# A change to a kernel

A Trainium2 kernel in raw Bass. Each change is traced through the code before it is run; then its result is given, and at the end why.

## The inputs

From the reference program:

~~~python
D_MODEL = 1024
BATCH = 1
SEQ = 512
DEPTH = 1
D_MIX = D_MODEL
GLA_HEADS = 4
GLA_DV = D_MIX // 2 // GLA_HEADS
GLA_DK = GLA_DV // 2
GLA_LOWRANK = 16
GLA_TAU = 16.0
GLA_CHUNK = 64
SWA_HEADS = 8
SWA_KV_HEADS = 2
SWA_HD = (D_MIX - GLA_HEADS * GLA_DV) // SWA_HEADS
SWA_WINDOW = 128
D_FF = 2816
CONV_K = 3
EPS = 1e-6
GLA_Q = GLA_HEADS * GLA_DK
GLA_K = GLA_HEADS * GLA_DK
GLA_V = GLA_HEADS * GLA_DV
GLA_R = GLA_HEADS * GLA_DV
SWA_Q = SWA_HEADS * SWA_HD
SWA_K = SWA_KV_HEADS * SWA_HD
SWA_V = SWA_KV_HEADS * SWA_HD
SPLITS = (GLA_Q, GLA_K, GLA_V, GLA_R, GLA_LOWRANK, SWA_Q, SWA_K, SWA_V)
P_IN = sum(SPLITS)
DEPTH_2 = 2
HEAD_DIM = 64
FOX_HEADS = 8
NSA_HEADS = 8
NSA_KV_GROUPS = 2
NSA_GROUP_SIZE = NSA_HEADS // NSA_KV_GROUPS
CMP_BLOCK = 32
CMP_STRIDE = 16
SLC_BLOCK = 64
N_SELECT = 16
WINDOW = 512
Q_BLOCK = 128
POOL_WINDOWS = (2, 4, 8, 16)
POOL_GROUP = D_MODEL // len(POOL_WINDOWS)
FFN_HIDDEN = -(-8 * D_MODEL // (3 * 256)) * 256
RMS_EPS = 1e-6
BIG = 1e30
def setup_inputs(seed=0):
    out = dict(first_inputs(seed))
    for name, value in second_inputs(seed + 1).items():
        if name != "x":
            out[name + "_2"] = value
    return out
def setup_inputs(seed=0):
    import zlib
    import numpy as np
    out = dict(_drawn_inputs(seed))
    spreads = {}
    factors = {'b_alpha': 2.935,
     'gla_norm': 5.276,
     'q_norm': 8.0,
     'k_norm': 8.0,
     'sinks': 33.816,
     'ffn_norm': 3.578,
     'conv_b': 3.412,
     'nsa_cmp_pe_2': 6.157,
     'pool_scale_2': 3.695}
    for name, (base, spread) in spreads.items():
        noise = np.random.default_rng([zlib.crc32(name.encode()), seed]).standard_normal(out[name].shape)
        drawn = base * np.exp(spread * noise) if base else spread * noise
        out[name] = __import__('jax').numpy.asarray(drawn.astype(out[name].dtype))
    for name, factor in factors.items():
        out[name] = (out[name] * factor).astype(out[name].dtype)
    return out
~~~

## The kernel

This version passes the check below. Parts that the changes do not touch are left out, as marked.

~~~python
import numpy as np
import concourse.bass as bass
from concourse import mybir
from contextlib import ExitStack
P = 128
S = 512
D = 1024
KD = D // P
FF = 2816
KF = FF // P
WU = 8
EPS = 1e-6
HD = 64
# ... lines 14 to 25 left out
FIRST, COUNT, ORDER = {}, {}, [p[0] for p in PHASES]
_n = 0
for _name, _c in PHASES:
    FIRST[_name], COUNT[_name] = _n, _c
# ... lines 30 to 42 left out
FLOW = [("norm", 0), ("gemm", "in_a"), ("mix_a", 0), ("gemm", "out_a"), ("norm", 1), ("gemm", "up_a"),
        ("gemm", "down_a"), ("norm", 2), ("gemm", "in_b"), ("mix_b", 0), ("gemm", "out_b"), ("post", 3),
# ... lines 45 to 49 left out
IN_HALVES = ["down_b0", "down_b1"]
HALF_BASE = {"down_b0": 0, "down_b1": 3}
KEPT = {FIRST[_p] + u: u - END_UNIT - 1 for _p in IN_HALVES for u in range(END_UNIT + 1, COUNT[_p] - 1)}
KEPT_AFTER = {FIRST[_p] + u: FIRST[_p] for _p in IN_HALVES for u in range(END_UNIT + 1, COUNT[_p] - 1)}
# ... lines 54 to 59 stand in the diff
RAMP = [4, 8]
SUMMED = [0, 4, 8]
FED = {4: "up_b0", 8: "up_b1"}
AHEAD = 3
# ... lines 64 to 70 left out
AHEAD_OF = {1: "up_a", 2: "in_b"}
# ... lines 72 to 80 left out
def build(nc, xT, vecs, conv, sinks, w_alpha2, pe, cmp_w1, cmp_w2, weights, yT, flow=FLOW):
# ... lines 82 to 87 left out
    with ctx:
        def sb(name, shape, dt=f32, where=ctx):
            return where.enter_context(nc.sbuf_tensor(name, shape, dt))
# ... lines 91 to 123 left out
        ma = ExitStack()
# ... lines 125 to 132 left out
        oh = sb("oh", [P, KD * S], f32r, ma)
        ol = sb("ol", [P, KD * S], f32r, ma)
        za = sb("za", [P, 15 * S], f32, ma)
        eb = sb("eb", [P, 2 * S], f32, ma)
        segm = sb("segm", [P, S], f32, ma)
        gvT = sb("gvT", [P, 4 * S], f32, ma)
        svT = sb("svT", [P, S], f32, ma)
        state = sb("state", [P, 2, NCH, P], f32, ma)
        blk64 = sb("blk64", [P, P], f32, ma)
        cmask = sb("cmask", [P, P], f32, ma)
# ... lines 143 to 149 stand in the diff
        fcA = sb("fcA", [P, 32], f32, ma)
        pT = sb("pT", [P, 2, 2, 2, P], f32, ma)
        rst2 = sb("rst2", [P, 2, S], f32, ma)
        ma.close()
# ... lines 154 to 167 left out
        pB = sb("pB", [P, 5, S], f32, mb)
# ... lines 169 to 201 left out
        ps = ctx.enter_context(nc.psum_tensor("ps", [P, 8, S], f32))
        raw_ready = [sem(f"raw_ready{i}") for i in range(RAW)]
        hi_done, lo_done, unit_done = sem("hi_done"), sem("lo_done"), sem("unit_done")
        down_done = sem("down_done")
        evac = {p: sem(f"evac_{p}") for p in names}
# ... lines 207 to 209 left out
        hid = {k: sem("hidden_" + k) for k in ("tap2", "tap1", "tap0", "silu", "prod", "ahi", "alo")}
# ... lines 211 to 219 left out
        ld_x, ld_gain, ld_vec, ld_cmp = [sem(f"ld_x{m}") for m in range(KD)], sem("ld_gain"), sem("ld_vec"), sem("ld_cmp")
# ... lines 221 to 223 left out
            "svT", "svT_c", "nsq", "nms", "nln", "nrstd", "nq", "bias", "zero", "logit", "logit_b", "lsig",
            "decay", "rest", "eb", "enb", "ed", "qe", "ke", "kd", "kdT_c", "masked", "gvT_c", "st", "oc",
            "misc", "s", "m", "p", "rec", "scaled", "t", "tc", "pv", "sig", "og", "ohi", "olo")}
# ... lines 227 to 233 stand in the diff
                "band", "gscale", "mcopy", "z", "zc_act", "zc_dve", "mean")}
            SWAP = {k: sem("swap_" + k) for k in ("ks", "kw", "fk0", "fk1")}
        BANK_MS = 4
# ... lines 237 to 242 left out
        RSTD_OF = {"in_a": 0, "up_a": 1, "in_b": 2, "up_b0": 4, "pool": 6, "up_b1": 8}
# ... lines 244 to 259 left out
        else:
            final_sem, final_count = evac[names[-1]], 8
        mix_unit = FIRST["in_b"]
        def units(eng, first, last, peel, step):
            for u in range(first, min(peel, last)):
                step(u, 0)
            first = max(first, peel)
# ... lines 267 to 290 left out
        def raw_of(n):
            return raw[n % RAW][:, :].rearrange("p (k c) -> p k c", c=S // 2) if n == POOL_1 else raw[n % RAW][:, :]
        def whigh(n):
            if n == 2:
                return oh[:, 0:WU * P]
            if n == OUT_2:
                return ahi[:, 3 * S:5 * S]
            if n == POOL_1:
                return map_pieces(alo, 8)
            if n in KEPT:
                return hhi[:, KEPT[n] * WU * P:KEPT[n] * WU * P + WU * P]
            return ahi[:, (16 + 2 * EXTRA[n]) * S:(18 + 2 * EXTRA[n]) * S] if n in EXTRA else whi[n % SPL][:, :]
# ... lines 303 to 313 left out
        ZSK, ZSV, ZLR, ZGK, ZGQ, ZGV, ZGR = 0, 1, 2, 3, 5, 7, 11
# ... lines 315 to 363 left out
        UNITS_B = ["gt", "kc", "vc", "ks", "vs", "q0", "kw", "vw"]
        for t in range(4):
            UNITS_B += [f"{k}{t}" for k in ("fv", "fq", "fk")] + ([f"q{t + 1}"] if t < 3 else [])
        UNIT = {name: u for u, name in enumerate(UNITS_B)}
        SOURCE = {"gt": 0, "q": 1, "kc": 5, "vc": 6, "ks": 7, "vs": 8, "kw": 9, "vw": 10}
# ... lines 369 to 372 left out
        def zrow(name):
            return tile(zb, SLOT[name])
# ... lines 375 to 430 left out
        FILLS = []
# ... lines 432 to 452 left out
        def _(sp):
# ... lines 454 to 459 left out
            def head_pair(t, n):
                first, c = SOURCE["q"] + 2 * (t % 2), HD * (t // 2)
# ... lines 462 to 466 left out
            for p in names:
                n0 = FIRST[p]
                def load(u, i, p=p, n0=n0):
                    n = n0 + u
                    if n >= RAW:
                        sp.wait_ge(lo_done, n - RAW + 1 + 4 * i)
# ... lines 473 to 479 left out
                    for (name, h), after in SWAPS if p in ("in_b", "out_b") else []:
# ... lines 481 to 494 left out
                    c = m * S + HALVES[half].start
                    sp.dma_start(yT[:, c:c + S // 2], x[:, c:c + S // 2]).then_inc(stored, 16)
            sp.wait_ge(stored, 2 * 16 * KD)
# ... lines 498 to 504 stand in the diff
                n_filled[0] += 1
                ins.then_inc(filled, 1)
                pool.wait_ge(filled, n_filled[0])
            def select(out, pattern, base, chan, op, value):
                return pool.affine_select(out=out, in_=out, compare_op=op, fill=value, base=base,
                                          pattern=pattern, channel_multiplier=chan)
            fill(pool.memset(ones[:, :], 1.0 / D))
            fill(pool.memset(epsc[:, :], EPS))
# ... lines 513 to 518 stand in the diff
            fill(pool.memset(segm[:, :].rearrange("p (n c) -> p n c", c=CHUNK)[:, :, 0:1], 0.0))
            fill(pool.memset(cmask[:, :], 1.0))
            fill(select(cmask[:, :], [[1, P]], 0, -1, ALU.is_ge, 0.0))
            fill(select(cmask[:, CHUNK:P], [[0, P - CHUNK]], -CHUNK, 1, ALU.is_ge, 0.0))
            fill(pool.memset(blk64[:, :], 1.0 / HD))
            fill(select(blk64[:, 0:HD], [[0, HD]], HD - 1, -1, ALU.is_ge, 0.0))
            fill(select(blk64[:, HD:P], [[0, HD]], -HD, 1, ALU.is_ge, 0.0))
            fill(pool.iota(distA[:, :], [[-1, 2 * P]], P, 1, allow_small_or_imprecise_dtypes=True))
            fill(select(distA[:, :], [[-1, 2 * P]], P, 1, ALU.is_ge, BIG))
            select(distA[:, :], [[1, 2 * P]], -1, -1, ALU.is_ge, BIG).then_inc(const_a, 1)
            if "in_a" in names:
# ... lines 530 to 536 left out
            if has_b:
# ... lines 538 to 562 left out
                pool.wait_ge(B["gate"], 3)
                for k in range(STEPS_B):
# ... lines 565 to 575 left out
                    for t in range(4):
                        if k == nsa_at(t) + 1:
                            pool.wait_ge(B["cmp"], 5 * t + 1)
                            pool.tensor_tensor(pg, pg, over_keys(cst[:, 0:8]), ALU.subtract).then_inc(B["cmp_pool"], 1)
# ... lines 580 to 582 left out
                    if k == NPAIR - 3:
# ... lines 584 to 586 left out
                        pool.tensor_copy(whigh(OUT_2), raw[OUT_2 % RAW][:, :]).then_inc(hi_done, 1)
                    if k == NPAIR - 1:
                        pool.wait_ge(hi_done, OUT_2 + 1)
                        pool.wait_ge(lo_done, OUT_2)
                        pool.tensor_tensor(wlow(OUT_2), raw[OUT_2 % RAW][:, :], whigh(OUT_2).bitcast(f32), ALU.subtract
                                           ).then_inc(lo_done, 1)
                    last_unit = [COUNT["in_b"] - 1] if k == NPAIR - 5 else []
                    for u in [u for u in finished_at("in_b", k - 1) if u < COUNT["in_b"] - 1] + last_unit if k else []:
                        n = mix_unit + u + 2
                        pool.wait_ge(hi_done, n + 1)
                        pool.wait_ge(lo_done, n)
                        pool.tensor_tensor(wlo[n % SPL][:, :], raw[n % RAW][:, :], whi[n % SPL][:, :].bitcast(f32),
                                           ALU.subtract).then_inc(lo_done, 1)
            def lower(e):
# ... lines 601 to 606 left out
                pool.tensor_copy(whigh(n), raw[n % RAW][:, :]).then_inc(hi_done, 1)
                pool.wait_ge(hi_done, n + 1)
                pool.wait_ge(lo_done, n)
                pool.tensor_tensor(wlow(n), raw[n % RAW][:, :], whigh(n).bitcast(f32), ALU.subtract).then_inc(lo_done, 1)
# ... lines 611 to 617 left out
            if "pool" in names:
# ... lines 619 to 626 left out
                pool.tensor_tensor(band[:, :, 0:P], band[:, :, 0:P],
                                   ident[:, :].rearrange("p (a t) -> p a t", a=1).broadcast_to([P, 2 * NPOOL, P]),
                                   ALU.subtract).then_inc(B["band"], 1)
                n = FIRST["pool"] + 3
                pool.wait_ge(hi_done, n + 1)
                pool.wait_ge(lo_done, n)
                pool.tensor_tensor(wlow(n), raw[n % RAW][:, :], whigh(n).bitcast(f32), ALU.subtract).then_inc(lo_done, 1)
# ... lines 634 to 642 left out
        def _(act):
            def split_hi(n, i):
# ... lines 645 to 663 left out
                act.activation(whigh(n), raw_of(n), ACT.Copy).then_inc(hi_done, 1)
# ... lines 665 to 682 left out
            def normalized(p, m, bank, scale):
                if p in XMODE:
                    act.wait_ge(evac[p], m + 1)
# ... lines 686 to 689 left out
                if p in XMODE:
                    act.activation(tile(hhi, m), tile(x, m), ACT.Copy, scale=col(GAIN[NEXT[p]], m)).then_inc(h_hi, 1)
                if m == KD - 1 and p in LAST_IN_HALVES:
                    for half in HALVES:
                        act.activation(sq[:, m % 2, half], ps[:, bank, half], ACT.Square, scale=scale).then_inc(sq_ready, 1)
                else:
                    act.activation(sq[:, m % 2, :], src, ACT.Square, scale=scale).then_inc(sq_ready, 1)
                if p not in XMODE and not (p == "pool" and m < DVE_COPIES):
                    act.activation(tile(mt, m), ps[:, bank, :], ACT.Copy).then_inc(evac[p], 1)
            def hidden(p, u, i):
# ... lines 700 to 703 left out
                if p == "up_a":
                    for s in range(2):
                        c = f + s * KF
                        act.wait_ge(evac[p], u + s + 4 * i)
# ... lines 708 to 712 left out
                else:
                    act.wait_ge(evac[p], u + 4 * i)
                    act.activation(sil[:, :], pre[:, 0, :], ACT.Silu).then_inc(k["silu"], 1)
                act.wait_ge(k["prod"], done + 1)
                act.activation(tile(ahi, f + fi), gated[:, :], ACT.Copy).then_inc(k["ahi"], 1)
            def gemm(p):
                n0, count = FIRST[p], ALONE.get(p, COUNT[p])
                if p[:2] == "up":
                    act.preload_act_table(ACT.Silu)
                if p[:4] == "down":
                    act.preload_act_table_set(LN_EXP)
                def step(u, i):
# ... lines 725 to 730 stand in the diff
                        evacuate(p, u, 0)
                    first = 5
                if n0 == 0 or p in AHEAD_OF.values():
                    evacuate(p, 0, 0)
                    first = 3
                if p in IN_HALVES:
                    units(act, first, END_UNIT + 3, count, step)
# ... lines 738 to 742 left out
                units(act, first, count, max(peel_of(p), first), step)
# ... lines 744 to 756 left out
            def half_row(p, m, half):
# ... lines 758 to 765 left out
                act.activation(half_tile(mt, m, half), src, ACT.Copy).then_inc(evac[p], 1)
# ... lines 767 to 810 left out
            def z_out(half, g):
                act.wait_ge(rcol_ready, half + 1)
                act.wait_ge(*map_done(half, g))
                for b in range(2 * half, 2 * half + ACT_Z[half, g]):
                    act.activation(zt[:, b, g * GW:g * GW + GW], ps[:, Z_BANK[g][half], (b % 2) * GW:(b % 2) * GW + GW],
                                   ACT.Copy, scale=rcol[:, b:b + 1]).then_inc(B["zc_act"], 1)
# ... lines 817 to 986 left out
            def mix_b():
# ... lines 988 to 1027 left out
                for g in range(2):
                    act.activation(gluv[HD:P, g, :, 0:NCMP], ps[HD:P, 3, g * NCMP:g * NCMP + NCMP]
                                   .rearrange("p (a n) -> p a n", a=1).broadcast_to([HD, NB, NCMP]),
                                   ACT.Gelu_apprx_tanh).then_inc(B["gelu"], 1)
                act.preload_act_table_set(LN_EXP)
                act.wait_ge(B["kcv"], 1)
                for g in range(2):
                    own, other = halves(g)
                    act.activation(kca[own, g, 0:NCMP], ps[own, 4, 0:NCMP], ACT.Copy).then_inc(B["cm_hi"], 1)
                    act.activation(kcb[other, g, 0:NCMP], ps[own, 4, 0:NCMP], ACT.Copy).then_inc(B["cm_hi"], 1)
                for k in range(STEPS_B):
                    if 0 <= k - 2 < NPAIR:
# ... lines 1040 to 1042 left out
                        for s in (2 * j, 2 * j + 1):
                            n = item(s)[3] + 1
                            act.wait_ge(B["t"], s + 1)
                            act.activation(pth[:, j % 2, 0:n, s % 2, :],
                                           ps[:, 2 + s % 2, 0:n * P].rearrange("p (j q) -> p j q", q=P), ACT.Copy
                                           ).then_inc(B["hi"], 1)
# ... lines 1049 to 1053 left out
                    if k == 0:
                        act.wait_ge(B["kcv"], 2)
                        for b in range(NB):
                            r = slice(32 * b, 32 * b + 32)
                            act.activation(vcs[r, b, :, 0:HD], ps[r, 2:4, 0:HD], ACT.Copy).then_inc(B["cm_hi"], 1)
                        beside(p, 9)
                    for o, (last, kind, t, c) in enumerate(FILLS):
                        if last + 4 == k:
# ... lines 1062 to 1064 left out
                            act.activation(sq[0:HD, o % 2, :], ps[HD:P, 4 + o % 2, :], ACT.Copy).then_inc(B["half"], 1)
# ... lines 1066 to 1074 left out
                    for kind, t, h in misc_at(k):
                        act.wait_ge(B["misc"], MISC_NO[kind, t, h] + 1)
                        if kind == "ct":
                            if t:
                                act.wait_ge(B["pv"], nsa_at(t - 1) + 8)
                            act.activation(pch[:, :], ps[:, 7, 0:2 * P], ACT.Copy).then_inc(B["ct_hi"], 1)
# ... lines 1081 to 1084 left out
                        if kind == "nc":
                            if t:
                                act.wait_ge(B["m"], 2 * (fox_at(t - 1) + 4))
                            act.activation(ncb[:, h, :], ps[:, 7, :], ACT.Copy, scale=-8.0).then_inc(B["misc_free"], 1)
                    for j, m in enumerate(OUT_ORDER):
                        if SPLIT_AT[j] == k:
                            act.wait_ge(unit_done, FIRST[p] + COUNT[p])
                            act.wait_ge(B["on"], out_added(m))
                            act.activation(tile(hhi, m), tile(outf, m), ACT.Copy).then_inc(B["ohi"], 1)
# ... lines 1094 to 1122 left out
                    mix_a()
                elif kind == "mix_b":
                    mix_b()
        @block.vector
# ... lines 1127 to 1132 stand in the diff
                if m == KD - 1 and p in LAST_IN_HALVES:
                    dve.wait_ge(sq_used, sq_base[p] + m)
                    for half in range(2):
                        cols = HALVES[half]
                        dve.wait_ge(sq_ready, sq_base[p] + m + half + 1)
                        dve.tensor_tensor(sumsq[:, cols], sumsq[:, cols], sq[:, m % 2, cols], ALU.add).then_inc(sq_used, 1)
# ... lines 1139 to 1142 left out
                dve.tensor_tensor(sumsq[:, :], sumsq[:, :], sq[:, m % 2, :], ALU.add).then_inc(sq_used, 1)
            def residual(p, m, bank):
                if p in XMODE:
                    dve.tensor_tensor(tile(x, m), ps[:, bank, :], tile(x, m), ALU.add).then_inc(evac[p], 1)
# ... lines 1147 to 1149 left out
            def evacuate(p, u, i):
                n = FIRST[p] + u
                if p[:2] == "in":
# ... lines 1153 to 1157 left out
                    bank = unit_bank(p, u)
                    out = arow(UNITS_A[u]) if p == "in_a" else zrow(UNITS_B[u])
                    dve.tensor_tensor(out, ps[:, bank, :], rstd[:, :], ALU.mult).then_inc(evac[p], 1)
# ... lines 1161 to 1173 left out
            def with_positions(kv, part):
                if kv == 0 and part == 0:
                    dve.wait_ge(ld_cmp, 16 * 12)
                dve.wait_ge(evac["in_b"], UNIT[("kc", "vc")[kv]] + 1)
                for g in range(2):
                    rows = slice(HD * g, HD * g + HD)
                    z = zrow(("kc", "vc")[kv])[rows, :].rearrange("p (n l a) -> p n l a", l=8, a=2)
                    add = cpe[rows, 32 * kv + 16 * part:32 * kv + 16 * part + 16].rearrange("p (n l a) -> p n l a", n=1, a=2)
# ... lines 1182 to 1185 left out
            def row_free(u):
# ... lines 1187 to 1190 left out
                if before == "gt":
                    dve.wait_ge(B["gt"], 1)
                    dve.wait_ge(B["forget"], 1)
                elif before in ("kc", "vc"):
                    dve.wait_ge(B["hid"], 2)
# ... lines 1196 to 1201 left out
            def hidden(p, u, i):
# ... lines 1203 to 1211 left out
                dve.tensor_tensor(pre[:, u % 2, :], ps[:, u % 4, :], rstd[:, :], ALU.mult).then_inc(evac[p], 1)
# ... lines 1213 to 1216 left out
                if p == "up_a":
                    for s in range(2):
# ... lines 1219 to 1225 left out
                        dve.scalar_tensor_tensor(out=cvt[:, s, 2:S], in0=pre[:, s, 0:S - 2],
                                                 scalar=convw[:, bass.ds(c + fi, 1)],
                                                 in1=cvt[:, s, 2:S], op0=ALU.mult, op1=ALU.add
# ... lines 1229 to 1231 left out
                else:
                    dve.wait_ge(evac[p], u + 1 + 4 * i)
# ... lines 1234 to 1239 left out
                dve.tensor_tensor(tile(alo, f + fi), gated[:, :], tile(ahi, f + fi).bitcast(f32),
                                  ALU.subtract).then_inc(k["alo"], 1)
            def gemm(p):
                n0, count = FIRST[p], ALONE.get(p, COUNT[p])
                if p in sq_base and p != "pool":
                    clear_sum(p)
# ... lines 1246 to 1251 stand in the diff
                    if p == "in_b" and u >= ALONE[p] - 4:
                        with_positions((u - ALONE[p] + 4) // 2, u % 2)
                first = 2
                if n0 in EXTRA:
                    dve.wait_ge(lo_done, n0 + AHEAD + 1)
                    split_lo(n0 + AHEAD + 1, 0)
                    for u in range(3):
                        evacuate(p, u, 0)
                    first = 5
                if n0 == 0:
                    evacuate(p, 0, 0)
                    first = 3
                if p in IN_HALVES:
                    units(dve, first, END_UNIT + 3, count, step)
# ... lines 1266 to 1270 left out
                units(dve, first, count, count if p == "in_b" else max(peel_of(p), first), step)
# ... lines 1272 to 1300 left out
            def squares_added(e, m):
# ... lines 1302 to 1305 left out
                dve.tensor_tensor(sumsq[:, :] if m == KD - 1 else ps[:, BANK_MS, :], sq[:, m % 2, :],
                                  ps[:, BANK_MS, :], ALU.add).then_inc(ramp_sum, 1)
# ... lines 1308 to 1316 left out
            def half_summed(p, m, half):
# ... lines 1318 to 1320 left out
                dve.tensor_tensor(sumsq[:, cols], sumsq[:, cols], sq[:, q % 2, cols], ALU.add).then_inc(sq_used, 1)
            def handover():
# ... lines 1323 to 1328 left out
                def half_post(m, half):
# ... lines 1330 to 1335 left out
                    dve.tensor_tensor(half_tile(x, m, half), half_tile(x, m, half), y, ALU.add).then_inc(x_done, 1)
                half_summed(p, 6, 0)
                def squares_added_up(i):
# ... lines 1339 to 1341 left out
                    dve.tensor_tensor(square_pair(0), square_pair(0), square_pair(i), ALU.add).then_inc(squares_sum, 1)
                half_summed(p, 7, 0)
                dve.wait_ge(rstd_ready, STAT_BASE[5] + 1)
                dve.wait_ge(evac[p], KD)
# ... lines 1346 to 1359 left out
                dve.wait_ge(evac[p], KD + 2)
# ... lines 1361 to 1374 left out
            def ramp(e):
                base = X_BASE[e]
                gain = gscale[:, 0:1] if e == 7 else col(GAIN[e])
                for half in range(2):
# ... lines 1379 to 1384 left out
                    dve.tensor_tensor(half_tile(x, 0, half), half_tile(x, 0, half), out, ALU.add).then_inc(x_done, 1)
                for m in range(1, KD):
# ... lines 1387 to 1393 left out
                    dve.tensor_tensor(tile(x, m), tile(x, m), out, ALU.add).then_inc(x_done, 1)
# ... lines 1395 to 1403 left out
            def last_post(half):
                dve.wait_ge(rstd_ready, STAT_BASE[LAST] + half + 1)
                dve.wait_ge(evac[ENDING], END_ROWS[0] + 2 * half + 2)
                for m in range(KD):
# ... lines 1408 to 1415 left out
                    if k is not None:
                        dve.wait_ge(last_scaled, KD * half + m + 1)
                        dve.tensor_tensor(half_tile(x, m, half), half_tile(x, m, half), out, ALU.add).then_inc(last_sum, 1)
            def mix_a():
                p = "in_a"
                def normed(i):
                    name = NORMS[i]
                    out = tile(za, ZGV + name) if i >= 5 else arow(name)
                    gain = "gla_norm" if i >= 5 else "k_norm" if i == 0 else "q_norm"
                    dve.wait_ge(A["nrstd"], i + 1)
                    if i >= 5:
                        dve.wait_ge(A["oc"], name + 1)
                    else:
                        dve.wait_ge(evac[p], UNIT_A[name] + 1)
# ... lines 1430 to 1436 stand in the diff
                                      ).then_inc(A["logit_b"], 1)
                beside(p, 6)
                normed(0)
                normed(1)
                dve.wait_ge(A["lsig"], 3)
                dve.scalar_tensor_tensor(out=la[:, :], in0=la[:, :], scalar=0.0, in1=eb[:, :], op0=ALU.min,
                                         op1=ALU.subtract).then_inc(A["decay"], 1)
                dve.wait_ge(A["decay"], 1)
                for t in range(2):
                    dve.tensor_tensor_scan(tile(cum, t), segm[:, :], tile(la, t), 0.0, ALU.mult, ALU.add
# ... lines 1447 to 1449 left out
                for t in range(2):
                    cv = tile(cum, t).rearrange("p (n c) -> p n c", c=CHUNK)
                    ev = tile(kd, t).rearrange("p (n c) -> p n c", c=CHUNK)
                    dve.tensor_tensor(ev, cv[:, :, CHUNK - 1:CHUNK].broadcast_to([P, NCH, CHUNK]), cv,
                                      ALU.subtract).then_inc(A["rest"], 1)
# ... lines 1455 to 1459 left out
                dve.wait_ge(evac[p], UNIT_A["gk1"] + 1)
# ... lines 1461 to 1465 left out
                dve.wait_ge(evac[p], UNIT_A["gq1"] + 1)
# ... lines 1467 to 1469 left out
                dve.wait_ge(evac[p], 10)
# ... lines 1471 to 1473 left out
                for k in range(STEPS_A):
# ... lines 1475 to 1491 left out
                    for kind, i, banks in misc_a_at(k):
# ... lines 1493 to 1499 left out
                        if kind == "cs":
                            t = i
                            for n in range(NCH - 1):
                                dve.wait_ge(A["st"], 1 + (0 if n == 0 else (NCH - 1) * t + n))
                                c = t * S + n * CHUNK + CHUNK - 1
                                dve.scalar_tensor_tensor(out=state[:, t, n + 1, :], in0=state[:, t, n, :],
                                                         scalar=eb[:, c:c + 1],
                                                         in1=ps[:, banks[n % 2], (n // 2) * P:(n // 2) * P + P],
                                                         op0=ALU.mult, op1=ALU.add).then_inc(A["st"], 1)
# ... lines 1509 to 1520 left out
                for h in range(5):
                    if h < 4:
                        dve.wait_ge(A["nq"], 6 + h)
                        dve.wait_ge(A["sig"], h + 1)
                        dve.tensor_tensor(tile(za, ZGV + h), tile(za, ZGV + h), tile(za, ZGR + h), ALU.mult
                                          ).then_inc(A["og"], 1)
                    if h:
                        dve.wait_ge(A["ohi"], 4 + h)
                        dve.tensor_tensor(tile(ol, h - 1), tile(za, ZGV + h - 1), tile(oh, h - 1).bitcast(f32), ALU.subtract
                                          ).then_inc(A["olo"], 1)
            def mix_b():
                p = "in_b"
                def convert(i):
# ... lines 1534 to 1536 left out
                    dve.scalar_tensor_tensor(out=dst[other, :], in0=zrow(name)[own, :], scalar=conv_scale(name, h),
                                             in1=dst[own, :].bitcast(f32), op0=ALU.mult, op1=ALU.subtract
                                             ).then_inc(B["conv_lo"], 1)
                def values(j, bank, out):
                    v = out.rearrange("p b h c -> p (b h) c")
# ... lines 1542 to 1548 stand in the diff
                convert(1)
                convert(2)
                convert(3)
                beside(p, 8)
                dve.wait_ge(B["fz_act"], 3)
                dve.scalar_tensor_tensor(out=pB[0:8, 0, :], in0=pB[0:8, 0, :], scalar=0.0, in1=pB[0:8, 1, :],
                                         op0=ALU.min, op1=ALU.subtract).then_inc(B["forget"], 1)
                dve.wait_ge(B["forget"], 2)
                dve.tensor_tensor_scan(pB[0:8, 2, :], invc[0:8, 0:1].broadcast_to([8, S]), pB[0:8, 0, :], 0.0,
                                       ALU.mult, ALU.add).then_inc(B["forget"], 1)
                for j in range(2):
                    values(j, j, vst[:, j, :, :, :]).then_inc(B["v_lo"], 1)
                dve.wait_ge(B["gx"], 1)
                gv = gates[:, :].rearrange("p (b c) -> p b c", c=HD)
                dve.tensor_scalar(gates[:, :], gates[:, :], 1.0, None, ALU.add).then_inc(B["gate"], 1)
                dve.wait_ge(B["gate"], 1)
                dve.reciprocal(gv[:, :, 32:56], gv[:, :, 32:56]).then_inc(B["gate"], 1)
                dve.wait_ge(const_b, 1)
                dve.wait_ge(B["gate"], 2)
                dve.tensor_scalar(gv[:, 0, 32:56:3], gv[:, 0, 32:56:3], seen[:, 0:1], None, ALU.mult).then_inc(B["gate"], 1)
                dve.tensor_tensor(esel[:, 0:8], ident[:, 0:8], ident[:, 32:40], ALU.add).then_inc(B["forget"], 1)
                dve.wait_ge(B["fz_act"], 4)
                dve.tensor_tensor(csr[32:40, :], pB[0:8, 2, :], csr[0:8, :].bitcast(f32), ALU.subtract
                                  ).then_inc(B["forget"], 1)
                evacuate(p, 9, 0)
                for g in range(2):
                    own, other = halves(g)
                    dve.wait_ge(B["cm_hi"], 2 * g + 2)
                    for dst, rows in ((kca, other), (kcb, own)):
                        dve.tensor_tensor(dst[rows, g, 0:NCMP], ps[own, 4, 0:NCMP], kca[own, g, 0:NCMP].bitcast(f32),
                                          ALU.subtract).then_inc(B["cm_lo"], 1)
                pg = pc[:, :, :].rearrange("p h (b n) -> p (h b) n", n=32)
                cmax, csum = cst[:, 0:8], cst[:, 8:16]
                dve.wait_ge(B["gate"], 3)
                for k in range(STEPS_B):
# ... lines 1584 to 1602 left out
                    if k == 0:
                        for b in range(NB):
                            r = slice(32 * b, 32 * b + 32)
                            dve.wait_ge(B["cm_hi"], 4 + b + 1)
                            dve.tensor_tensor(vcs[r, b, :, HD:P], ps[r, 2:4, 0:HD],
                                              vcs[r, b, :, 0:HD].bitcast(f32), ALU.subtract).then_inc(B["cm_lo"], 1)
                    if k == 1:
                        split_lo(FIRST[p] + 11, 0)
                    if 0 <= k - 2 < NPAIR:
                        j = k - 2
                        for s in (2 * j, 2 * j + 1):
                            n = item(s)[3] + 1
                            dve.wait_ge(B["hi"], s + 1)
                            dve.tensor_tensor(ptl[:, j % 2, 0:n, s % 2, :],
                                              ps[:, 2 + s % 2, 0:n * P].rearrange("p (j q) -> p j q", q=P),
                                              pth[:, j % 2, 0:n, s % 2, :].bitcast(f32), ALU.subtract
                                              ).then_inc(B["lo"], 1)
# ... lines 1620 to 1636 left out
                    for t in range(4):
                        cmp = B["cmp"]
                        if k == nsa_at(t):
                            dve.wait_ge(B["misc"], MISC_NO["cs", t, 0] + 1)
                            dve.scalar_tensor_tensor(out=pc[:, :, :],
# ... lines 1642 to 1644 left out
                                                     op0=ALU.mult, op1=ALU.add).then_inc(B["misc_free"], 1)
# ... lines 1646 to 1648 left out
                        if k == nsa_at(t) + 3:
                            dve.wait_ge(B["cexp"], 2 * t + 2)
                            dve.tensor_reduce(csum, pg, AX.X, ALU.add).then_inc(cmp, 1)
# ... lines 1652 to 1671 left out
            def pool_layer():
# ... lines 1673 to 1683 left out
                dve.wait_ge(lo_done, FIRST[p] + 4)
# ... lines 1685 to 1703 left out
        def _(pe_):
            def three(out, n, j, hi, lo, start, stop):
                wh, wl = whigh(n)[:, j * P:j * P + P], wlow(n)[:, j * P:j * P + P]
                pe_.matmul(out, wh, hi, start=start, stop=False)
                pe_.matmul(out, wh, lo, start=False, stop=False)
                return pe_.matmul(out, wl, hi, start=False, stop=stop)
# ... lines 1710 to 1712 left out
                else:
                    pe_.wait_ge(A["olo"] if p == "out_a" else B["olo"], k + 1)
            def block_mm(p, u, j, bank, first, last):
# ... lines 1716 to 1721 stand in the diff
                    u, j = ALONE[p] + g // 8, g % 8
                    if j == 0:
                        pe_.wait_ge(lo_done, FIRST[p] + u + 1)
                        if unit_bank(p, u) < 4:
                            pe_.wait_ge(evac[p], u - 3)
                        elif unit_bank(p, u - 1) == 6:
                            pe_.wait_ge(evac[p], u)
# ... lines 1729 to 1731 left out
            def gemm(p):
                n0 = FIRST[p]
                up = {"down_a": "up_a", "down_b0": "up_b0", "down_b1": "up_b1"}.get(p)
                def step(u, i):
# ... lines 1736 to 1744 left out
                    pe_.wait_ge(lo_done, n + 1 + 4 * i)
                    if up:
                        if u == 0:
                            pe_.wait_ge(hid["alo"], pair_base[up] + KF - 1)
                        for j in range(WU):
                            m, r = (WU * u + j) // KF, (WU * u + j) % KF
                            if r == 0 and m >= 4:
                                pe_.wait_ge(evac[p], m - 3)
                            if m == 0 and r == KF - 1:
                                pe_.wait_ge(hid["alo"], pair_base[up] + KF)
# ... lines 1755 to 1759 left out
                    if u >= 4:
                        pe_.wait_ge(evac[p], u - 3 + 4 * i)
# ... lines 1762 to 1780 left out
            def ending(p):
                n0 = FIRST[p]
                def block(g, out, cols, first, last):
                    n, j, r = n0 + g // WU, g % WU, g % KF
                    wh, wl = whigh(n)[:, j * P:j * P + P], wlow(n)[:, j * P:j * P + P]
                    hi, lo = tile(ahi, r)[:, cols], tile(alo, r)[:, cols]
# ... lines 1787 to 1789 left out
                pe_.wait_ge(lo_done, n0 + END_UNIT + 1)
# ... lines 1791 to 1793 left out
                for half in range(2):
                    for m in END_ROWS:
                        pe_.wait_ge(evac[p], m - 3 if half == 0 else m - 1)
                        for g in range(KF * m, KF * m + KF):
                            if g % WU == 0:
                                pe_.wait_ge(lo_done, n0 + g // WU + 1)
# ... lines 1800 to 1862 left out
            def mix_a():
# ... lines 1864 to 1902 left out
                def misc(kind, i, banks):
                    for bank in banks:
                        pe_.wait_ge(*freed_a(kind, i, bank))
# ... lines 1906 to 1918 left out
                    if kind == "gv":
                        pe_.wait_ge(evac[p], UNIT_A[f"gv{i}"] + 1)
# ... lines 1921 to 1935 left out
                    if kind == "o":
# ... lines 1937 to 1943 left out
                        for n in range(NCH):
                            for hh in range(2):
                                rows, c = slice(HD * hh, HD * hh + HD), ZGQ * S + i * S + n * CHUNK
                                last = pe_.matmul(ps[:, banks[hh], n * CHUNK:n * CHUNK + CHUNK], state[rows, i, n, :],
                                                  za[rows, c:c + CHUNK], start=False, stop=n == NCH - 1)
                    if kind != "nm":
# ... lines 1950 to 1956 stand in the diff
                                         ident[:, :])
                last.then_inc(A["svT"], 1)
                mean(0, 4)
                mean(1, 5)
                for t in range(2):
# ... lines 1962 to 1968 stand in the diff
                mean(2, 4)
                beside(p, 32, 38)
                pe_.wait_ge(A["zero"], 2)
# ... lines 1972 to 1985 left out
                for u in range(2):
                    pe_.wait_ge(lo_done, FIRST["out_a"] + u + 1)
# ... lines 1988 to 1990 left out
            def mix_b():
                p = "in_b"
                def transposed(name, bank):
                    for b in range(NB):
                        last = pe_.transpose(ps[:, bank, b * P:b * P + P], zrow(name)[:, b * P:b * P + P], ident[:, :])
                    return last
                beside(p, 0, 8)
# ... lines 1998 to 2003 stand in the diff
                pe_.wait_ge(B["pe"], 16)
                for l in range(16):
                    for kv in range(2):
# ... lines 2007 to 2010 left out
                        if l == 15:
                            last.then_inc(B["hid"], 1)
                beside(p, 8, 16)
                pe_.wait_ge(const_b, 1)
                pe_.wait_ge(B["gelu"], 1)
# ... lines 2016 to 2018 left out
                last.then_inc(B["kcv"], 1)
                pe_.wait_ge(B["gelu"], 3)
# ... lines 2021 to 2023 left out
                last.then_inc(B["kcv"], 1)
                def early(j):
                    if j == 0:
                        pe_.wait_ge(evac[p], COUNT[p])
                        pe_.wait_ge(B["misc_free"], len(MISC))
                    pe_.wait_ge(B["olo"], j + 1)
                    for u in range(2):
                        if j == 0:
                            pe_.wait_ge(lo_done, FIRST["out_b"] + u + 1)
# ... lines 2033 to 2053 left out
                def turned(s):
                    pe_.wait_ge(B["scaled"], s + 1)
                    if s >= 2:
                        pe_.wait_ge(B["lo"], s - 1)
# ... lines 2058 to 2060 left out
                def products(k):
                    kind, t, c = PAIRS[k]
                    o = fill_of(k)
                    bank, end = 4 + o % 2, FILLS[o][0]
                    first = k == (FILLS[o - 1][0] + 1 if o else 0)
                    if first and o >= 2:
                        pe_.wait_ge(B["on"], added(o - 1))
                    pe_.wait_ge(B["lo"], 2 * k + 2)
# ... lines 2069 to 2140 left out
            def pool_layer():
# ... lines 2142 to 2149 left out
                def linear(half, g):
                    n = FIRST[p] + g // 2
                    pe_.wait_ge(lo_done, n + 1)
                    for b in (2 * half, 2 * half + 1):
                        out = ps[:, Z_BANK[g][half], (b % 2) * GW:(b % 2) * GW + GW]
                        for k in range(2):
# ... lines 2156 to 2158 left out
                            hi, lo = [h[:, m * S + b * P:m * S + b * P + P] for h in (ahi, alo)]
# ... lines 2160 to 2227 left out
def arrays_of(i):
# ... lines 2229 to 2234 left out
    in_a = np.concatenate([_pairs(sq, 1), sk, sv, lr, gk, gq, gv, gr], 1)
# ... lines 2236 to 2240 left out
    gt = np.zeros((D, P), f)
    gt[:, 0:8] = ff
    gt[:, 32:56] = ng
    in_b = np.concatenate([gt, _pairs(nq, 1), kc, vc, ks, vs, kw, vw, fv, fq, fk], 1)
# ... lines 2245 to 2248 left out
        "in_a": _tiles(in_a, 19), "out_a": _tiles(out_a, 8),
        "up_a": _up(i["w_up"][0][:, 0:FF], i["w_up"][0][:, FF:]), "down_a": _down(i["w_down"][0]),
        "in_b": _tiles(in_b, 23), "out_b": _tiles(out_b, 8),
# ... lines 2252 to 2290 left out
~~~

## The check

Each version is built for the chip and then run in the instruction-level simulator with its race detector on. The run must end, and the outputs must be finite and agree with the reference within bounds. A version can fail by a data race, a semaphore race, a deadlock, NaN or inf, wrong values, a read of memory that it has not written, or a refusal by the build. The simulator fills memory that was never written with NaN and refuses most reads of bytes that still belong to an earlier tile. The race detector takes semaphore waits and drains, with what follows from them, as order. Queue order serves between TensorE's matmuls and transposes, except in the row-tile case below; on another engine it does not order a compute instruction's write after an earlier compute instruction's read, whatever the distance. It also counts as data races, when nothing orders them, two engines on one PSUM bank and 32-partition quadrant, reads included; two matmuls from different row tiles of one tiling mode into one bank and quadrant; and two Pool instructions in which different Q7 cores both read or both write the same 16 partitions, the cores being counted from each operand's start partition. A wait on an engine's compute instruction covers its earlier compute instructions. Most reads of SBUF or PSUM bytes last written under another tensor's name are refused, padding included.

## Change 1, to the kernel above

~~~diff
--- before.py
+++ after.py
@@ -54,6 +54,7 @@
 END_LAST = {FIRST[_p] + COUNT[_p] - 1: FIRST[_p] + END_UNIT for _p in IN_HALVES}
 POOL_0, POOL_1 = FIRST["pool"], FIRST["pool"] + 1
 OUT_2 = FIRST["out_b"] + 2
+SMALL = {FIRST["in_a"] + 3: (16, 32), FIRST["in_b"]: (HD, HD)}
 GAIN = {0: "mix_norm", 1: "ffn_norm", 2: "g00", 3: "g01", 4: "g02", 5: "g03", 6: "g10", 7: "g11",
         8: "g12", 9: "g13"}
 STREAMED = {1: "out_a", 2: "down_a", 3: "out_b", 5: "down_b0", 7: "pool", 9: "down_b1"}
@@ -143,7 +144,7 @@
         biasA = sb("biasA", [P, NHEADS, 2 * P + 16], f32, ma)
         distA = sb("distA", [P, 2 * P], f32, ma)
         sink = sb("sink", [P, NHEADS], f32, ma)
-        wal = sb("wal", [16, 2 * P], f32, ma)
+        wal = sb("wal", [HD, 2 * P], f32, ma)
         pA = sb("pA", [P, 6, 2 * P + 16], f32, ma)
         nmA = sb("nmA", [P, 32], f32, ma)
         smA = sb("smA", [P, 32], f32, ma)
@@ -227,7 +228,7 @@
         B = {}
         if has_b:
             B = {k: sem("b_" + k) for k in (
-                "gt", "gx", "gate", "forget", "fz_act", "pe", "hid", "gelu", "kcv", "cm_hi",
+                "gt", "gt_low", "gt_sum", "gx", "gate", "forget", "fz_act", "pe", "hid", "gelu", "kcv", "cm_hi",
                 "cm_lo", "vt", "v_hi", "v_lo", "conv_hi", "conv_lo", "const_r",
                 "misc", "misc_free", "cmp", "cmp_pool", "cexp", "ct_hi", "ct_lo", "nc",
                 "s", "m", "p", "fac", "scaled", "t", "hi", "lo", "pv", "half", "on", "ohi", "olo",
@@ -498,7 +499,6 @@
         @block.gpsimd
         def _(pool):
             pool.dma_start(convw[:, :], conv).then_inc(ld_vec, 16)
-            pool.dma_start(wal[:, :], w_alpha2).then_inc(ld_vec, 16)
             pool.dma_start(sink[:, :], sinks).then_inc(ld_vec, 16)
             n_filled = [0]
             def fill(ins):
@@ -513,6 +513,9 @@
             fill(pool.memset(zero[:, :].bitcast(f32), 0.0))
             fill(pool.memset(ident[:, :], 0.0))
             select(ident[:, :], [[-1, P]], 0, 1, ALU.not_equal, 1.0).then_inc(const_0, 1)
+            fill(pool.memset(wal[:, :], 0.0))
+            for row in (0, 32):
+                pool.dma_start(wal[row:row + 16, :], w_alpha2).then_inc(ld_vec, 16)
             for c in range(MAXW):
                 fill(pool.memset(invc[:, c:c + 1], 1.0 / (c + 1)))
             fill(pool.memset(segm[:, :], 1.0))
@@ -725,6 +728,9 @@
                     if n0 + u != OUT_2:
                         split_hi(n0 + u, i)
                     evacuate(p, u - 2, i)
+                    if p == "in_b" and u == 2:
+                        act.wait_ge(evac[p], UNIT["gt"] + 1)
+                        act.activation(pB[0:HD, 1, :], zrow("gt")[HD:P, :], ACT.Copy).then_inc(B["gt_low"], 1)
                 first = 2
                 if n0 in EXTRA:
                     for u in range(3):
@@ -1127,6 +1133,12 @@
         def _(dve):
             def split_lo(n, i):
                 dve.wait_ge(hi_done, n + 1 + 4 * i)
+                if n in SMALL:
+                    w, c = SMALL[n]
+                    both = whigh(n).rearrange("p (k c) -> p k c", c=P)
+                    dve.tensor_tensor(both[:, :, c:c + w], raw_of(n).rearrange("p (k c) -> p k c", c=P)[:, :, 0:w],
+                                      both[:, :, 0:w].bitcast(f32), ALU.subtract).then_inc(lo_done, 1)
+                    return
                 dve.tensor_tensor(wlow(n), raw_of(n), whigh(n).bitcast(f32),
                                   ALU.subtract).then_inc(lo_done, 1)
             def summed(p, m):
@@ -1246,6 +1258,10 @@
                 def step(u, i):
                     if n0 + u == OUT_2 + 1:
                         dve.wait_ge(lo_done, n0 + u)
+                    if p == "in_b" and u == 3:
+                        dve.wait_ge(B["gt_low"], 1)
+                        dve.tensor_tensor(zrow("gt")[0:HD, :], zrow("gt")[0:HD, :], pB[0:HD, 1, :], ALU.add
+                                          ).then_inc(B["gt_sum"], 1)
                     if n0 + u != OUT_2:
                         split_lo(n0 + u, i)
                     evacuate(p, u - 2, i)
@@ -1430,7 +1446,7 @@
                     dve.scalar_tensor_tensor(out=out, in0=out, scalar=col(gain), in1=rst2[:, i % 2, :],
                                              op0=ALU.mult, op1=ALU.mult).then_inc(A["nq"], 1)
                 gk, gq = za[:, ZGK * S:ZGK * S + 2 * S], za[:, ZGQ * S:ZGQ * S + 2 * S]
-                dve.wait_ge(ld_vec, 48)
+                dve.wait_ge(ld_vec, 64)
                 for t in range(2):
                     dve.wait_ge(A["logit"], t + 1)
                     dve.tensor_scalar(tile(la, t), ps[:, 6 + t, :], col("b_alpha", t), None, ALU.add
@@ -1542,7 +1558,7 @@
                     dve.wait_ge(B["v_hi"], j + 1)
                     return dve.tensor_tensor(v[:, :, HD:P], ps[:, bank, :].rearrange("p (a d) -> p a d", d=HD),
                                              v[:, :, 0:HD].bitcast(f32), ALU.subtract)
-                dve.wait_ge(evac[p], UNIT["gt"] + 1)
+                dve.wait_ge(B["gt_sum"], 1)
                 dve.tensor_scalar(pB[0:8, 0, :], zrow("gt")[0:8, :], vec[0:8, VEC["b_f"]:VEC["b_f"] + 1], None, ALU.add
                                   ).then_inc(B["forget"], 1)
                 convert(0)
@@ -1716,6 +1732,10 @@
                 hi, lo = tile(hhi, j), tile(hlo, j)
                 if p == "out_a":
                     hi, lo = tile(oh, j), tile(ol, j)
+                if FIRST[p] + u in SMALL:
+                    w = whigh(FIRST[p] + u)[:, j * P:j * P + P]
+                    pe_.matmul(ps[:, bank, :], w, hi, start=first, stop=False)
+                    return pe_.matmul(ps[:, bank, :], w, lo, start=False, stop=last)
                 return three(ps[:, bank, :], FIRST[p] + u, j, hi, lo, first, last)
             def beside(p, start, end):
                 for g in range(start, end):
@@ -1950,7 +1970,7 @@
                         last.then_inc(A["misc"], 1)
                 beside(p, 0, 8)
                 pe_.wait_ge(const_a, 1)
-                pe_.wait_ge(ld_vec, 48)
+                pe_.wait_ge(ld_vec, 64)
                 pe_.wait_ge(evac[p], UNIT_A["lr"] + 1)
                 for b in range(NB):
                     last = pe_.transpose(ps[:, 7, b * P:b * P + P], za[:, ZSV * S + b * P:ZSV * S + b * P + P],
@@ -1962,7 +1982,7 @@
                     if t:
                         beside(p, 8, 12)
                         pe_.wait_ge(A["svT_c"], 1)
-                    pe_.matmul(ps[:, 6 + t, :], wal[:, t * P:t * P + P], za[0:16, ZLR * S:ZLR * S + S],
+                    pe_.matmul(ps[:, 6 + t, :], wal[:, t * P:t * P + P], za[0:HD, ZLR * S:ZLR * S + S],
                                start=True, stop=True).then_inc(A["logit"], 1)
                 beside(p, 12, 32)
                 pe_.wait_ge(A["nln"], 1)
@@ -1998,6 +2018,7 @@
                 pe_.wait_ge(evac[p], ALONE[p])
                 for j, name in enumerate(("vs", "vw")):
                     transposed(name, j).then_inc(B["vt"], 1)
+                pe_.wait_ge(B["gt_sum"], 1)
                 for b in range(NB):
                     last = pe_.transpose(ps[:, 2, b * HD:b * HD + HD], zrow("gt")[0:HD, b * P:b * P + P], ident[0:HD, 0:HD])
                 last.then_inc(B["gt"], 1)
~~~

### Trace

1. The hunks in order.
- `SMALL` names two units: in_a unit 3 with (16, 32), in_b unit 0 with (64, 64).
- `wal` grows from 16 to 64 partitions, with the same 1024 bytes per partition.
- Semaphores `gt_low` and `gt_sum` are added.
- Pool: the early `wal` DMA goes. A memset of `wal` and two DMAs, to rows 0:16 and 32:48, come after `ident`.
- ACT gemm `step`: at in_b, u == 2, `zrow("gt")[64:128]` is copied to `pB[0:64, 1, :]`, incrementing `gt_low`.
- DVE `split_lo`: a SMALL unit writes its low part into spare columns of `whigh(n)`.
- DVE gemm `step`: at in_b, u == 3, wait on `gt_low`, add, increment `gt_sum`.
- DVE mix_a: `ld_vec` 48 becomes 64. DVE mix_b waits on `gt_sum`.
- PE `block_mm`: two matmuls for a SMALL unit. PE mix_a: `ld_vec` 64, and K = 64 for the logit. PE mix_b waits on `gt_sum` before transposing `gt`.

2. `wal` on Pool. `fill` does `ins.then_inc(filled, 1)` and then `pool.wait_ge(filled, n_filled[0])`, so the memset has completed before either DMA is issued. The DMAs write 16 rows each, at 0 and 32, disjoint. Rows 16:32 and 48:64 keep zeros. `ld_vec` receives convw 16, sink 16, wal 16 + 16 = 64, and the printed waits use 64, the full total. That closes the partial-count question for the printed waits; any other `ld_vec` wait is among the lines left out.

3. The low part in `split_lo`. `raw_of(n)` and `whigh(n)` are 1024 wide, viewed as k = 8, c = 128. For lr the write takes columns 32:48 of each block, and the reads take 0:16. For gt the write takes 64:128 and the reads 0:64. Do write and read overlap? No: 48 > 32 ≥ 16, and 64:128 against 0:64. The instruction follows `dve.wait_ge(hi_done, n + 1 + 4 * i)`, so the copy that first wrote these columns has landed. PE reads after `pe_.wait_ge(lo_done, n + 1 + 4 * i)`. Ordered on both sides. Whether in_a unit 3 is `lr` rests on `UNITS_A`, which is left out. `UNITS_B[0]` is `"gt"`, printed.

4. The arithmetic. `block_mm` now forms w·hi with start=first and w·lo with stop=last. Output rows 0:w hold wh·(hi+lo), rows c:c+w hold wl·(hi+lo). Their sum is the old three products plus wl·lo, which is small. For lr the sum is taken by the logit matmul, since `wal` repeats `w_alpha2` at rows 32:48, and `za[0:HD, ...]` is written on all partitions by the evacuation from `ps[:, bank, :]`. Columns 16:32 of the lr unit meet zero rows of `wal`; the padding in `arrays_of` is left out, but `_tiles(in_a, 19)` counts a whole 128-column tile for lr.

5. The logit matmul now spans 64 rows from partition 0, into banks 6 and 7. Could another row tile write the same bank unordered? Bank 7 is written before by `svT` transposes of 128 rows, and t = 1 waits on `svT_c`. Bank 6 is read by DVE after `A["logit"]`. The later `state` matmuls at row 64 come through `freed_a`, whose body is left out. No fault is shown.

6. The operands for gt. The ACT copy starts its input at partition 64 and its output at 0, both quadrant starts, in SBUF. The DVE add has two SBUF inputs, both starting at partition 0, so the hazard the Trainium skill's VectorE page gives for inputs in different quadrants does not arise. `pB[0:64, 1, :]` is written by ACT before DVE reads it, provided the copy is issued.

7. Is the copy issued? It stands inside ACT's `step(u, i)`, under `if p == "in_b" and u == 2`. The calls of `step` depend on `first`. ACT's gemm has:
- `first = 2`
- `if n0 in EXTRA:` ... `first = 5`
- `if n0 == 0 or p in AHEAD_OF.values():` then `evacuate(p, 0, 0)` and `first = 3`.

`AHEAD_OF = {1: "up_a", 2: "in_b"}`, so for p = "in_b" the last branch is taken and `first` is 3, whatever EXTRA holds. in_b is not in `IN_HALVES`, whose members are down_b0 and down_b1. ACT reaches `units(act, first, count, max(peel_of(p), first), step)` with first = 3.

8. By hand through `units`: `for u in range(first, min(peel, last)): step(u, 0)` gives u from 3 up to the peel point, and the rest starts at `max(first, peel)` ≥ 3. A middle trip and the last trip have larger u still. u = 2 never occurs on ACT for in_b. The direct `evacuate(p, 0, 0)` does not go through `step`, so it does not issue the copy. `B["gt_low"]` has one printed increment, in that copy, so its value stays 0. Lines 738 to 742 are left out; no printed line puts `first` back to 2, and `evacuate(p, 0, 0)` has already stood in for step 2.

9. DVE's side. Its special case is only `if n0 == 0:`, without `AHEAD_OF`. For in_b, `first` stays 2 unless the unit is in EXTRA. `EXTRA` is left out, but `whigh` for extra units indexes `ahi`, while `"in_b" and u == 3` is traced below on the ordinary path. `units(dve, first, count, count if p == "in_b" else ..., step)` unrolls u = 2, 3, ... u = 2: `split_lo`, `evacuate(p, 0, 0)`, evac = 1. u = 3: `dve.wait_ge(B["gt_low"], 1)` with the value at 0. DVE stops there, before `split_lo(n0 + 3)`.

10. What follows. `lo_done` does not pass unit 3, so PE stops at its unit 3 wait. ACT may go a little further and then waits on evac or on free split buffers. Were DVE in the EXTRA path, with first = 5, u == 3 would be skipped too and `gt_sum` would never rise. Then `dve.wait_ge(B["gt_sum"], 1)` in mix_b and PE's `pe_.wait_ge(B["gt_sum"], 1)` would hang. Both branches end in a wait that nothing satisfies.

11. Remaining places. PE's wait on `gt_sum` before the transposes of `zrow("gt")[0:HD]` and DVE's wait before `pB[0:8, 0, :]` would order the sum correctly if it were made. `pB[0:HD, 1, :]` is reused later as `pB[0:8, 1, :]`, which DVE reads behind `fz_act`; the write for that comes after mix_b begins and is not reached.

12. Weighing. The weight packing, `wal` and the `ld_vec` counts hold on the printed lines. The copy that feeds `gt_low` sits in a step ACT skips for in_b, because `first = 3`, while DVE waits for it at u == 3. That is certain on every schedule and precedes any output. The forecast is a hang in the in_b phase. What doubt remains lies in the left-out lines around ACT's gemm.

Verdict before the run: it deadlocks (chance of passing: 4 in 100).

### Result

The version deadlocked.

~~~text
DeadlockException: Deadlock detected!
simulate(): machine quiescent with 46 timeline(s) still parked — deadlock:
  core 0 I-1814: parked on SemWait { wait: SyncWait { sync_type: semaphore, id: 106, ant_name: Some("unit_done"), wait_mode: sem_ge_imm, wait_value: Some(97), wait_reg: None }, receive_overhead_ns: 8 }
  core 0 I-236: parked on SemWait { wait: SyncWait { sync_type: semaphore, id: 105, ant_name: Some("lo_done"), wait_mode: sem_ge_imm, wait_value: Some(97), wait_reg: None }, receive_overhead_ns: 0 }
  core 0 I-4027: parked on SemWait { wait: SyncWait { sync_type: semaphore, id: 204, ant_name: Some("b_gt_low"), wait_mode: sem_ge_imm, wait_value: Some(1), wait_reg: None }, receive_overhead_ns: 7 }
  core 0 I-757: parked on SemWait { wait: SyncWait { sync_type: semaphore, id: 207, ant_name: Some("b_gate"), wait_mode: sem_ge_imm, wait_value: Some(3), wait_reg: None }, receive_overhead_ns: 8 }
  core 0 I-7731: parked on SemWait { wait: SyncWait { sync_type: semaphore, id: 105, ant_name: Some("lo_done"), wait_mode: sem_ge_imm, wait_value: Some(97), wait_reg: None }, receive_overhead_ns: 29 }
[cut]
~~~

## Trying a fix

Steps 7 to 9 found it. The message's `b_gt_low` wait for 1 is DVE's at `u == 3`; the two `lo_done` waits for 97 need unit 93 + 3, which DVE never splits. The copy must be issued once, straight after ACT's direct `evacuate(p, 0, 0)`.

~~~diff
--- before.py
+++ after.py
@@ -729,7 +729,4 @@
                         split_hi(n0 + u, i)
                     evacuate(p, u - 2, i)
-                    if p == "in_b" and u == 2:
-                        act.wait_ge(evac[p], UNIT["gt"] + 1)
-                        act.activation(pB[0:HD, 1, :], zrow("gt")[HD:P, :], ACT.Copy).then_inc(B["gt_low"], 1)
                 first = 2
                 if n0 in EXTRA:
@@ -739,4 +736,7 @@
                 if n0 == 0 or p in AHEAD_OF.values():
                     evacuate(p, 0, 0)
+                    if p == "in_b":
+                        act.wait_ge(evac[p], UNIT["gt"] + 1)
+                        act.activation(pB[0:HD, 1, :], zrow("gt")[HD:P, :], ACT.Copy).then_inc(B["gt_low"], 1)
                     first = 3
                 if p in IN_HALVES:
~~~

ACT now issues the copy before its step 3. DVE writes `gt` and raises `evac` in its step 2, before it waits for `gt_low`, so no printed wait forms a cycle provided unit 2's high part is split ahead, which is likely. The count is one. The risks are `pB` sharing bytes with something still live, and the packed low parts, which the hang kept from being compared. A pass is likely. Chance of passing: 80 in 100.

The patched version passed the check.

The run confirms that one copy issued after ACT's direct `evacuate(p, 0, 0)` raises `gt_low` and so meets DVE's wait, and that the packed low parts pass the check; the patched version was not run on a chip. The patch cures the fault and gives up no part of the change. That unit 2's high part is split ahead was a guess at left-out lines; the pass agrees with it.

## Why change 1 failed

The rule that decides the case is in the code: a wait needs an increment that is really issued. Before the change, DVE's mix_b waited on `evac[p]` at `UNIT["gt"] + 1`, an increment that DVE's own evacuation of the unit makes. No printed wait depended on ACT running a step u = 2 for in_b. A chip would hang too: the Trainium skill's page on debugging hangs lists unsatisfiable semaphore waits as a cause.

The trace in hindsight. The forecast was right. Steps 7 and 8 decided it, and they hold: `first` is 3 on ACT for in_b, so u = 2 never occurs in `step`.

Step 9 left open whether in_b lies in `EXTRA`; the message settles it, since DVE is parked on `gt_low`, a wait reached only at u = 3. The doubt over the lines left out around ACT's gemm is settled too: nothing there raised `gt_low`. Steps 3, 4 and 5 rested partly on left-out lines (`UNITS_A`, the padding, `freed_a`), and step 11 on the unprinted write of `pB[0:8, 1, :]`. The patched version keeps those parts, so the check accepted them; that settles nothing about the chip.

To carry over. When an instruction with an increment is placed under a condition on the step index, check that this engine's own loop really runs that index for that phase, since the engine that waits may start its loop at another one.
